# A change to a kernel

A Trainium2 kernel in raw Bass. Each change is traced through the code before it is run; then its result is given, and at the end why.

## The inputs

From the reference program:

~~~python
D_MODEL = 1024
BATCH = 1
SEQ = 1024
DEPTH = 1
MIX_WIDTH = D_MODEL
ATT_WIDTH = MIX_WIDTH // 2
RNN_WIDTH = MIX_WIDTH - ATT_WIDTH
N_ATT_HEADS = 4
ATT_HEAD_DIM = ATT_WIDTH // N_ATT_HEADS
QK_DIM = ATT_HEAD_DIM // 2
N_RNN_BLOCKS = 8
RNN_BLOCK = RNN_WIDTH // N_RNN_BLOCKS
CONV_WIDTH = 4
LRU_C = 8.0
N_GROUPS = 4
EXPERTS_PER_GROUP = 8
N_EXPERTS = N_GROUPS * EXPERTS_PER_GROUP
TOP_K = 2
EXPERT_FF = D_MODEL // 2
Q_BLOCK = 128
MOE_CHUNK = 128
NORM_EPS = 1e-6
HEAD_NORM_EPS = 1e-5
IN_COLS = 3 * ATT_WIDTH + 2 * RNN_WIDTH
kernel_name = 'hymba_diffattn_rglru_hiermoe'
_drawn_inputs = setup_inputs
def setup_inputs(seed: int = 0) -> dict:
    key = jax.random.key(seed)
    ks = jax.random.split(key, 24)
    f32 = jnp.float32
    nrm = lambda k, shape, scale: jax.random.normal(k, shape, f32) * scale
    u = jax.random.uniform(ks[12], (DEPTH, RNN_WIDTH), f32, 0.9, 0.999)
    sa = u ** (1.0 / LRU_C)
    return {
        'x': jax.random.normal(ks[0], (BATCH, SEQ, D_MODEL), f32),
        'mix_norm_w': 1.0 + nrm(ks[1], (DEPTH, D_MODEL), 0.02),
        'w_in': nrm(ks[2], (DEPTH, D_MODEL, IN_COLS), D_MODEL ** -0.5),
        'lambda_q1': nrm(ks[3], (DEPTH, QK_DIM), 0.1),
        'lambda_k1': nrm(ks[4], (DEPTH, QK_DIM), 0.1),
        'lambda_q2': nrm(ks[5], (DEPTH, QK_DIM), 0.1),
        'lambda_k2': nrm(ks[6], (DEPTH, QK_DIM), 0.1),
        'head_norm_w': 1.0 + nrm(ks[7], (DEPTH, ATT_HEAD_DIM), 0.02),
        'conv_w': nrm(ks[8], (DEPTH, CONV_WIDTH, RNN_WIDTH), CONV_WIDTH ** -0.5),
        'conv_b': nrm(ks[9], (DEPTH, RNN_WIDTH), 0.01),
        'w_rgate': nrm(ks[10], (DEPTH, N_RNN_BLOCKS, RNN_BLOCK, RNN_BLOCK), RNN_BLOCK ** -0.5),
        'b_rgate': nrm(ks[11], (DEPTH, RNN_WIDTH), 0.01),
        'w_igate': nrm(ks[13], (DEPTH, N_RNN_BLOCKS, RNN_BLOCK, RNN_BLOCK), RNN_BLOCK ** -0.5),
        'b_igate': nrm(ks[14], (DEPTH, RNN_WIDTH), 0.01),
        'lru_lambda': jnp.log(sa) - jnp.log1p(-sa),
        'w_out': nrm(ks[15], (DEPTH, MIX_WIDTH, D_MODEL), MIX_WIDTH ** -0.5),
        'ffn_norm_w': 1.0 + nrm(ks[16], (DEPTH, D_MODEL), 0.02),
        'w_router_group': nrm(ks[17], (DEPTH, D_MODEL, N_GROUPS), D_MODEL ** -0.5),
        'b_router_group': nrm(ks[18], (DEPTH, N_GROUPS), 0.01),
        'w_router_expert': nrm(ks[19], (DEPTH, D_MODEL, N_EXPERTS), D_MODEL ** -0.5),
        'b_router_expert': nrm(ks[20], (DEPTH, N_EXPERTS), 0.01),
        'w_exp_gate': nrm(ks[21], (DEPTH, N_EXPERTS, D_MODEL, EXPERT_FF), D_MODEL ** -0.5),
        'w_exp_up': nrm(ks[22], (DEPTH, N_EXPERTS, D_MODEL, EXPERT_FF), D_MODEL ** -0.5),
        'w_exp_down': nrm(ks[23], (DEPTH, N_EXPERTS, EXPERT_FF, D_MODEL), EXPERT_FF ** -0.5),
        'final_norm_w': 1.0 + nrm(jax.random.fold_in(key, 99), (D_MODEL,), 0.02),
    }
def setup_inputs(seed=0):
    import zlib
    import numpy as np
    out = dict(_drawn_inputs(seed))
    spreads = {}
    factors = {'lambda_q2': 35.024,
     'b_rgate': 35.199,
     'b_igate': 33.283,
     'b_router_group': 3.235,
     'b_router_expert': 4.45,
     'final_norm_w': 8.156}
    for name, (base, spread) in spreads.items():
        noise = np.random.default_rng([zlib.crc32(name.encode()), seed]).standard_normal(out[name].shape)
        drawn = base * np.exp(spread * noise) if base else spread * noise
        out[name] = __import__('jax').numpy.asarray(drawn.astype(out[name].dtype))
    for name, factor in factors.items():
        out[name] = (out[name] * factor).astype(out[name].dtype)
    return out
~~~

## The kernel

This version passes the check below. Parts that the changes do not touch are left out, as marked.

~~~python
from contextlib import ExitStack
import concourse.bass as bass
from concourse import mybir
P = 128
F32 = mybir.dt.float32
F32R = mybir.dt.float32r
I32 = mybir.dt.int32
U32 = mybir.dt.uint32
ALU = mybir.AluOpType
ACT = mybir.ActivationFunctionType
AX = mybir.AxisListType
SEQ = 1024
D = 1024
KT = D // P
TT = SEQ // P
# ... lines 16 to 18 left out
QK = 64
# ... lines 20 to 33 left out
        self.eng, self.sem, self.n, self.i, self.per, self.mark = eng, sem, 0, None, 0, 0
# ... lines 35 to 57 left out
def project_and_recur(nc, io, persist):
    mixT, qkvT, ident = persist["mixT"], persist["qkvT"], persist["ident"]
    with ExitStack() as ctx:
        sb = lambda name, shape, dt=F32: ctx.enter_context(nc.sbuf_tensor(name, shape, dt))
        sem = lambda name: ctx.enter_context(nc.semaphore(name))
# ... lines 63 to 74 left out
        stat = sb("stat", [P, 3, TT])
# ... lines 76 to 78 left out
        junk, xn_sb, norm_w = tmp[0:2], tmp[2:4], tmp[4]
# ... lines 80 to 82 left out
        norm_w_in = sem("norm_w_in")
# ... lines 84 to 92 left out
        root_ready = sem("root_ready")
# ... lines 94 to 116 left out
        def _(sp):
            for c in range(2):
                sp.dma_start(x_sb(c), io["x"][0][c * P:(c + 1) * P, :]).then_inc(x_in[c], 16)
            sp.dma_start(norm_w[:, :], io["mix_norm_w"][0].partition_broadcast(P)).then_inc(norm_w_in, 16)
# ... lines 121 to 141 left out
        def _(pool):
# ... lines 143 to 148 left out
            for g, src in enumerate((io["w_rgate"], io["w_igate"])):
# ... lines 150 to 158 left out
        def _(act):
            link = Link(act, act_own)
            act.wait_ge(ident0, 3)
            def square(i, c):
                act.wait_ge(x_in[c], i * 16 + 16)
                link(act.activation(junk[c][:, :], x_sb(i * 2 + c), ACT.Square,
                                    accum_out=stat[:, 0, span(i * 2 + c, 1)]))
                act.activation(stat[:, 1, span(i * 2 + c, 1)], stat[:, 0, span(i * 2 + c, 1)], ACT.Sqrt,
                               bias=eps[:, 0:1], scale=1.0 / D).then_inc(root_ready, 1)
            def high(i, c):
                act.wait_ge(turned, i * 2 + (c + 3))
                act.activation(hT_hi[:, :, span(i * 2 * P + c * P, P)],
                               ps_t[c][:, :, :].rearrange("p a (k n) -> p (a k) n", n=P), ACT.Copy).then_inc(hi_out, 1)
            def split_high(n, c):
# ... lines 173 to 175 left out
                act.activation(w_hi[:, c % 2], w_raw[:, c // 2, :, (c % 2) * P:(c % 2 + 1) * P],
                               ACT.Copy).then_inc(w_hi_ready, 1)
            def evacuate(n, dst, c):
                act.wait_ge(proj_done, n + 3)
                act.activation(dst, ps[c % 2][:, :, :].rearrange("p a n -> p (a n)"), ACT.Copy).then_inc(proj_out, 1)
            def gates(i, c):
# ... lines 182 to 188 left out
                act.activation(t_sb[:, :], r_sb[:, :], ACT.Tanh, scale=soft[:, 6, bass.ds(t, 1)]).then_inc(tanh_ready, 1)
                act.activation(a_sb[:, :], r_sb[:, :], ACT.Exp, scale=soft[:, 7, bass.ds(t, 1)]).then_inc(tanh_ready, 1)
# ... lines 191 to 193 left out
            square(0, 0)
            square(0, 1)
            with act.Fori(0, TT // 2 - 1) as i:
                link.loop(i, 2)
                for c in range(2):
                    high(i, c)
                    square(i + 1, c)
# ... lines 201 to 205 left out
            act.activation(soft[:, 2, :], soft[:, 1, :], ACT.Exp, scale=-1.0).then_inc(exp_ready, 1)
# ... lines 207 to 224 left out
            for c in range(4):
                if c < 3:
                    split_high((17 + c, 16 * 5), c + 1)
                if c == 3:
                    act.wait_ge(lru_done, CT + 1)
                    act.activation(q_parts[:, 0], qkvT[:, 0], ACT.Copy).then_inc(hi_out, 1)
                    act.activation(k_parts[:, 0], qkvT[:, 4], ACT.Copy).then_inc(hi_out, 1)
                evacuate(16 + c, qkvT[:, 8 + c], c)
        @block.vector
        def _(dve):
            link = Link(dve, dve_own)
            dve.sem_inc(w_free, 2)
            dve.sem_inc(lru_done, 1)
            def scale(i, c):
                dve.wait_ge(root_ready, i * 2 + (c + 1))
                link(dve.reciprocal(stat[:, 2, span(i * 2 + c, 1)], stat[:, 1, span(i * 2 + c, 1)]))
                dve.wait_ge(turned, i * 2 + (c + 1))
                dve.scalar_tensor_tensor(out=xn_sb[c][:, :], in0=x_sb(i * 2 + c),
                                         scalar=stat[:, 2, span(i * 2 + c, 1)],
                                         in1=norm_w[:, :], op0=ALU.mult, op1=ALU.mult).then_inc(xn_ready, 1)
# ... lines 245 to 249 left out
            dve.wait_ge(norm_w_in, 16)
            scale(0, 0)
            scale(0, 1)
            with dve.Fori(0, TT // 2 - 1) as i:
                link.loop(i, 2)
                for c in range(2):
                    scale(i + 1, c)
                    low(i, c)
            link.end(TT // 2 - 1)
            def split_low(n, c):
# ... lines 260 to 263 left out
                if c % 2 == 1:
                    dve.wait_ge(w_lo_ready, n)
                    dve.sem_inc(w_free, 1)
            def convolve(t):
                x_t = mixT[:, bass.ds(t + 4, 1)].rearrange("p o n -> p (o n)")
                link(dve.tensor_scalar(conv_x[:, :], x_t, chan[:, bass.ds(t + 12, 1)], chan[:, bass.ds(t + 16, 1)],
                                       ALU.mult, ALU.add))
                for back in (1, 2, 3):
                    link(dve.scalar_tensor_tensor(
                        out=conv_x[:, back:], in0=mixT[:, bass.ds(t + 4, 1), 0:SEQ - back].rearrange("p o n -> p (o n)"),
                        scalar=chan[:, bass.ds(t + 4 * (3 - back), 1)],
                        in1=conv_x[:, back:], op0=ALU.mult, op1=ALU.add))
                dve.sem_inc(conv_ready, 1)
            def recur(t):
                dve.wait_ge(tanh_ready, t * 2 + 2)
                link(dve.tensor_tensor(r_sb[:, :], a_sb[:, :], a_sb[:, :], ALU.mult))
                dve.scalar_tensor_tensor(out=t_sb[:, :], in0=r_sb[:, :], scalar=1.0, in1=t_sb[:, :],
                                         op0=ALU.add, op1=ALU.mult).then_inc(ratio_ready, 1)
# ... lines 282 to 284 left out
                link(dve.tensor_tensor_scan(r_sb[:, :], a_sb[:, :], i_sb[:, :], 0.0, ALU.mult, ALU.add))
# ... lines 286 to 299 left out
            link(dve.tensor_scalar(soft[:, 3, :], soft[:, 2, :], 2.0, None, ALU.add))
            link(dve.reciprocal(soft[:, 3, :], soft[:, 3, :]))
# ... lines 302 to 304 left out
            for odd in range(17, 2, -2):
                link(dve.scalar_tensor_tensor(out=soft[:, 5, :], in0=soft[:, 5, :], scalar=1.0 / odd,
                                              in1=soft[:, 4, :], op0=ALU.add, op1=ALU.mult))
            link(dve.scalar_tensor_tensor(out=soft[:, 5, :], in0=soft[:, 5, :], scalar=1.0, in1=soft[:, 3, :],
                                          op0=ALU.add, op1=ALU.mult))
            link(dve.scalar_tensor_tensor(out=soft[:, 5, :], in0=soft[:, 5, :], scalar=2.0, in1=soft[:, 0, :],
                                          op0=ALU.mult, op1=ALU.add))
# ... lines 312 to 330 left out
            for n, parts in enumerate((q_parts, k_parts)):
# ... lines 332 to 334 left out
        def _(pe):
            for free, n in ((turned, 2), (lo_out, 2), (proj_done, 2), (proj_out, 2), (gates_done, 1), (gates_read, 1)):
                pe.sem_inc(free, n)
# ... lines 338 to 380 left out
def attend(nc, io, persist):
    mixT, qkvT, ident, head_ss = (persist[n] for n in ("mixT", "qkvT", "ident", "head_ss"))
    with ExitStack() as ctx:
        sb = lambda name, shape, dt=F32: ctx.enter_context(nc.sbuf_tensor(name, shape, dt))
        sem = lambda name: ctx.enter_context(nc.semaphore(name))
# ... lines 386 to 389 left out
        v_nat = sb("v_nat", [P, HEADS, TT, DH])
        bias8 = sb("bias8", [P, SEQ])
        prob = sb("prob", [P, 4, 2, SEQ])
        attT = sb("attT", [P, 2, SEQ])
        junk = sb("junk", [P, 2, DH])
        lam_in = sb("lam_in", [P, 4, QK])
        lam = sb("lam", [P, 8])
        row_max = sb("row_max", [P, TT, 2])
        neg_max = sb("neg_max", [P, TT, 2])
        row_sum = sb("row_sum", [P, TT, 2])
        inv_sum = sb("inv_sum", [P, TT, 2])
        coef = sb("coef", [P, TT])
        ps_s = [ctx.enter_context(nc.psum_tensor(f"ps_s{c}", [P, SEQ], F32)) for c in range(2)]
        ps_t = ctx.enter_context(nc.psum_tensor("ps_t", [P, SEQ], F32))
        ps_o = [ctx.enter_context(nc.psum_tensor(f"ps_o{n}", [P, HALF], F32)) for n in range(2)]
        lam_loaded = sem("lam_loaded")
        lam_sums = sem("lam_sums")
        lam_exp = sem("lam_exp")
        pool_own = sem("pool_own")
        bias_ready = sem("bias_ready")
        v_ready = sem("v_ready")
        qk_high = sem("qk_high")
        qk_split = sem("qk_split")
        qk_in = [sem(f"qk_in{n}") for n in range(3)]
        scores_done = sem("scores_done")
        scores_read = sem("scores_read")
        max_ready = sem("max_ready")
        exp_done = sem("exp_done")
        att_ready = sem("att_ready")
        turned = sem("turned")
        turned_out = sem("turned_out")
        pv_done = sem("pv_done")
        out_scaled = sem("out_scaled")
        out_squared = sem("out_squared")
        dve_own = sem("dve_own2")
        dve_seen = sem("dve_seen")
        block = ctx.enter_context(nc.Block("attend"))
        loads = [(0, TT // 2, slice(HALF, SEQ), True, True), (1, TT - 1, slice(P, HALF), False, True),
                 (1, TT, slice(0, P), False, True), (2, TT, slice(0, HALF), True, False)]
        dmas = [8, 8, 4]
        width = [(TT - s) * P for s in range(TT)]
        tile_of = [TT - 1 - s for s in range(TT)]
        def pipeline(eng, emit, link=None, per=0):
            for s in range(TT):
                emit(0, s)
            with eng.Fori(1, HEADS - 1) as h:
                if link:
                    link.loop(h - 1, per)
                for s in range(TT):
                    emit(h, s)
            if link:
                link.end(HEADS - 2)
            for s in range(TT):
                emit(HEADS - 1, s)
            for s in range(4):
                emit(HEADS, s)
        def behind(h, s, k):
            head, e = (h, s - k) if s >= k else (h - 1, s - k + TT)
            return None if isinstance(h, int) and not 0 <= head < HEADS else (h * TT + (s - k), head, e)
        def last(h):
            return isinstance(h, int) and h >= HEADS - 1
        def turn_number(h, s):
            return h * (TT + 1) + (s - 1 if s == 0 or isinstance(h, int) and h == HEADS else s)
        def v_number(h):
            return 1 if isinstance(h, int) and h == 0 else h * (TT + 1)
        def tile(tensor, n):
# ... lines 456 to 463 stand in the diff
                    for row in range(2):
                        dst = slice(QK * row, QK * row + QK)
                        if want_k:
                            sp.dma_start(kk[dst, :, c, cols].bitcast(F32), k_parts[src, :, cols].bitcast(F32)
                                         ).then_inc(qk_in[n], 16)
                        if want_q:
                            sp.dma_start(qq[dst, c, cols].bitcast(F32), q_parts[src, row, cols].bitcast(F32)
# ... lines 471 to 476 stand in the diff
                    sp.wait_ge(scores_done, h * TT + (used - TT))
                    arrange(n, cols, want_q, want_k)
            sp.dma_start(qkvT[:, 0:KT], io["w_out"][0].rearrange("(k p) n -> p k n", p=P)).then_inc(persist["wout_in"], 16)
        @block.gpsimd
        def _(pool):
            pool.iota(bias8[:, :], [[8, SEQ]], base=-8 * (SEQ - P), channel_multiplier=-8,
                      allow_small_or_imprecise_dtypes=True).then_inc(pool_own, 1)
            pool.wait_ge(pool_own, 1)
            pool.affine_select(out=bias8[:, :], in_=bias8[:, :], compare_op=ALU.is_ge, fill=-BIG,
                               base=SEQ - P, pattern=[[-1, SEQ]], channel_multiplier=1).then_inc(pool_own, 1)
            pool.wait_ge(pool_own, 2)
            with pool.Fori(0, HEADS) as h:
                pool.wait_ge(scores_read, h * TT + 1)
                pool.sem_inc(pool_own, 1)
                pool.tensor_scalar(bias8[:, :], bias8[:, :], 2.0 ** (-8.0 / HEADS), 1.0,
                                   ALU.mult, ALU.mult).then_inc(bias_ready, 1)
                pool.tensor_copy(vT[:, :], tile(qkvT, h + 8)).then_inc(v_ready, 1)
        @block.scalar
        def _(act):
            act.wait_ge(lam_sums, 2)
            act.activation(lam[:, 2:4], lam[:, 0:2], ACT.Exp).then_inc(lam_exp, 1)
            def split(h):
                act.wait_ge(qk_in[2], h * (16 * dmas[2]))
                act.activation(q_parts[:, 0], tile(qkvT, h), ACT.Copy).then_inc(qk_high, 1)
                act.activation(k_parts[:, 0], tile(qkvT, h + 4), ACT.Copy).then_inc(qk_high, 1)
            def emit(h, s):
                if s == 1 and not (isinstance(h, int) and h == HEADS):
                    act.wait_ge(turned, v_number(h))
                    act.activation(v_nat[:, span(h, 1)].rearrange("p o k n -> p (o k) n"),
                                   ps_t[:, :].rearrange("p (k n) -> p k n", n=P), ACT.Copy).then_inc(turned_out, 1)
                if at := behind(h, s, 2):
                    n, head, e = at
                    act.wait_ge(turned, turn_number(h, s))
                    act.wait_ge(pv_done, n + 1)
                    act.activation(attT[:, e % 2, 0:width[e]], ps_t[:, 0:width[e]], ACT.Copy).then_inc(turned_out, 1)
                if at := behind(h, s, 0):
                    n, head, e = at
                    act.wait_ge(max_ready, n + 1)
                    for c in range(2):
                        ins = act.activation(prob[:, e % 4, c, 0:width[e]], prob[:, e % 4, c, 0:width[e]], ACT.Exp,
                                             bias=neg_max[:, e, c:c + 1], scale=QK ** -0.5,
                                             accum_out=row_sum[:, e, c:c + 1])
                    ins.then_inc(exp_done, 1)
                if s == 2 and not last(h):
                    split(h + 1)
                if at := behind(h, s, 4):
                    n, head, e = at
                    act.wait_ge(out_scaled, n + 1)
                    act.activation(junk[:, e % 2], ps_o[e % 2][:, 0:DH], ACT.Square, scale=inv_sum[:, e, 0:1],
                                   accum_out=head_ss[:, span(head * TT + tile_of[e], 1)]).then_inc(out_squared, 1)
            act.sem_inc(qk_high, 2)
            pipeline(act, emit)
        @block.vector
        def _(dve):
            link = Link(dve, dve_own)
            dve.sem_inc(scores_read, 1)
            dve.wait_ge(lam_loaded, 64)
            for n in range(2):
                dve.tensor_tensor_reduce(lam_in[:, 2 * n, :], lam_in[:, 2 * n, :], lam_in[:, 2 * n + 1, :], 1.0, 0.0,
                                         ALU.mult, ALU.add, lam[:, n:n + 1]).then_inc(lam_sums, 1)
            dve.wait_ge(lam_exp, 1)
            link(dve.tensor_tensor(lam[:, 4:5], lam[:, 3:4], lam[:, 2:3], ALU.subtract))
            link(dve.tensor_scalar(lam[:, 5:6], lam[:, 4:5], -LAM_INIT, None, ALU.add))
            def split(h):
                dve.wait_ge(qk_high, h * 2 + 2)
                dve.tensor_tensor(q_parts[:, 1], tile(qkvT, h), q_parts[:, 0].bitcast(F32), ALU.subtract).then_inc(qk_split, 1)
                dve.tensor_tensor(k_parts[:, 1], tile(qkvT, h + 4), k_parts[:, 0].bitcast(F32), ALU.subtract).then_inc(qk_split, 1)
            def emit(h, s):
                if at := behind(h, s, 0):
                    n, head, e = at
                    if s == 0:
                        dve.wait_ge(bias_ready, h + 1)
                    dve.wait_ge(scores_done, n + 1)
                    dve.sem_inc(dve_seen, 1)
                    b = bias8[:, SEQ - width[e]:SEQ]
                    dve.tensor_tensor_reduce(prob[:, e % 4, 0, 0:width[e]], ps_s[0][:, 0:width[e]], b, 1.0, -3e38,
                                             ALU.add, ALU.max, row_max[:, e, 0:1])
                    link(dve.tensor_tensor_reduce(prob[:, e % 4, 1, 0:width[e]], ps_s[1][:, 0:width[e]], b, 1.0,
                                                  -3e38, ALU.add, ALU.max, row_max[:, e, 1:2]))
                    dve.sem_inc(scores_read, 1)
                    dve.tensor_scalar(neg_max[:, e, :], row_max[:, e, :], -(QK ** -0.5), None,
                                      ALU.mult).then_inc(max_ready, 1)
                if at := behind(h, s, 1):
                    n, head, e = at
                    dve.wait_ge(exp_done, n + 1)
                    link(dve.reciprocal(inv_sum[:, e, :], row_sum[:, e, :]))
                    link(dve.scalar_tensor_tensor(out=coef[:, e:e + 1], in0=row_sum[:, e, 0:1], scalar=lam[:, 5:6],
                                                  in1=inv_sum[:, e, 1:2], op0=ALU.mult, op1=ALU.mult))
                    dve.scalar_tensor_tensor(out=prob[:, e % 4, 0, 0:width[e]], in0=prob[:, e % 4, 1, 0:width[e]],
                                             scalar=coef[:, e:e + 1], in1=prob[:, e % 4, 0, 0:width[e]],
                                             op0=ALU.mult, op1=ALU.add).then_inc(att_ready, 1)
                if s == 2 and not last(h):
                    split(h + 1)
                if at := behind(h, s, 4):
                    n, head, e = at
                    dve.wait_ge(pv_done, n + 3)
                    o = mixT[:, span(head + 4, 1), tile_of[e] * P:tile_of[e] * P + P]
                    dve.tensor_scalar(o.rearrange("p o n -> p (o n)"), ps_o[e % 2][:, 0:DH], inv_sum[:, e, 0:1], None,
                                      ALU.mult).then_inc(out_scaled, 1)
            dve.sem_inc(qk_split, 2)
            pipeline(dve, emit, link, per=3 * TT)
        @block.tensor
        def _(pe):
            for free, n in ((turned_out, 1), (pv_done, 2), (out_squared, 2)):
                pe.sem_inc(free, n)
            for n in range(1, 3):
                pe.sem_inc(qk_in[n], 16 * dmas[n])
            def scores(h, s):
                if s == 0:
                    for n in range(2):
                        pe.wait_ge(qk_in[n], h * (16 * dmas[n]) + 16 * dmas[n])
                if s == TT // 2:
                    pe.wait_ge(qk_in[2], h * (16 * dmas[2]) + 16 * dmas[2])
                pe.wait_ge(scores_read, h * TT + (s + 1))
                qt = slice(tile_of[s] * P, tile_of[s] * P + P)
                for c in range(2):
                    for part in range(2):
                        for lo in range(0, width[s], HALF):
                            cols = slice(lo, min(lo + HALF, width[s]))
                            mm = pe.matmul(ps_s[c][:, cols], qq[:, c, qt], kk[:, part, c, cols], start=part == 0,
                                           stop=part == 1)
                mm.then_inc(scores_done, 1)
            def emit(h, s):
                if behind(h, s, 0):
                    scores(h, s)
                if s == 1 and not (isinstance(h, int) and h == HEADS):
                    pe.wait_ge(turned_out, v_number(h))
                    pe.wait_ge(v_ready, h + 1)
                    for k in range(TT):
                        mm = pe.transpose(ps_t[:, k * P:(k + 1) * P], vT[:, k * P:(k + 1) * P], ident[:, :])
                    mm.then_inc(turned, 1)
                if at := behind(h, s, 2):
                    n, head, e = at
                    pe.wait_ge(att_ready, n + 1)
                    pe.wait_ge(turned_out, turn_number(h, s))
                    for k in range(TT - e):
                        mm = pe.transpose(ps_t[:, k * P:(k + 1) * P], prob[:, e % 4, 0, k * P:(k + 1) * P], ident[:, :])
                    mm.then_inc(turned, 1)
                if at := behind(h, s, 3):
                    n, head, e = at
                    pe.wait_ge(turned_out, (turn_number(h, s - 1) if s else turn_number(h - 1, TT - 1)) + 1)
                    pe.wait_ge(out_squared, n + 1)
                    for k in range(TT - e):
                        mm = pe.matmul(ps_o[e % 2][:, 0:DH], attT[:, e % 2, k * P:(k + 1) * P],
                                       v_nat[:, span(head, 1), k, :].rearrange("p o n -> p (o n)"),
                                       start=k == 0, stop=k == TT - e - 1)
                    mm.then_inc(pv_done, 1)
            pipeline(pe, emit)
def stage(a, b, k):
    n, half, par = a * 2 + (b - k), a + (b - k) // 2, (b - k) % 2
    return None if isinstance(a, int) and not 0 <= n < TT else (n, half, par)
def tile_steps(eng, emit, link=None, per=0):
    for b in (-1, 0, 1):
        emit(0, b)
    with eng.Fori(0, 2) as i:
        if link:
            link.loop(i, per)
        emit(i, 2)
        emit(i, 3)
    if link:
        link.end(2)
    for b in (6, 7, 8, 9):
        emit(0, b)
def need(eng, sem, value):
    if not isinstance(value, int) or value > 0:
        eng.wait_ge(sem, value)
def mix_out(nc, io, persist):
    mixT, ident, head_ss, logits = (persist[n] for n in ("mixT", "ident", "head_ss", "logits"))
    with ExitStack() as ctx:
        sb = lambda name, shape, dt=F32: ctx.enter_context(nc.sbuf_tensor(name, shape, dt))
        sem = lambda name: ctx.enter_context(nc.semaphore(name))
# ... lines 648 to 655 left out
        x2_sb = sb("x2_sb", [P, 2, D])
        norm_w = sb("ffn_w", [P, D])
# ... lines 658 to 661 left out
        stat = sb("stat3", [P, 3, TT])
# ... lines 663 to 680 left out
        root_ready = sem("root3_ready")
# ... lines 682 to 691 left out
        def _(sp):
            sp.dma_start(head_w[:, :], io["head_norm_w"][0].partition_broadcast(P)).then_inc(small_in, 16)
            sp.dma_start(norm_w[:, :], io["ffn_norm_w"][0].partition_broadcast(P)).then_inc(small_in, 16)
            sp.dma_start(w_rt[:, :, 0:NG], io["w_router_group"][0].rearrange("(k p) n -> p k n", p=P)).then_inc(small_in, 16)
            sp.dma_start(w_rt[:, :, NG:], io["w_router_expert"][0].rearrange("(k p) n -> p k n", p=P)).then_inc(small_in, 16)
            sp.dma_start(b_rt[:, 0:NG], io["b_router_group"][0].partition_broadcast(P)).then_inc(small_in, 16)
            sp.dma_start(b_rt[:, NG:], io["b_router_expert"][0].partition_broadcast(P)).then_inc(small_in, 16)
            def emit(a, b):
                if at := stage(a, b, -1):
                    n, half, par = at
                    need(sp, x2_ready, n - 1)
                    sp.dma_start(x_sb[:, par], io["x"][0][span(n * P, P), :]).then_inc(x_in[par], 16)
                if at := stage(a, b, 1):
                    n, half, par = at
                    sp.wait_ge(x2_ready, n + 1)
                    sp.dma_start(persist["x2_d"][span(n * P, P), :], x2_sb[:, par]).then_inc(x2_out[par], 16)
# ... lines 708 to 719 left out
        def _(act):
            link = Link(act, act_own)
            act.wait_ge(eps_set, 2)
            act.activation(head_r[:, :], head_ss[:, :], ACT.Sqrt, bias=eps[:, 0:1], scale=1.0 / DH).then_inc(head_root, 1)
            def emit(a, b):
                if at := stage(a, b, -1):
                    n, half, par = at
                    need(act, y_done, n - 1)
                    act.wait_ge(c_turned, n + 1)
                    act.activation(c_hi[:, par, 0:4], ps_c[par][:, :].rearrange("p (k n) -> p k n", n=P),
                                   ACT.Copy).then_inc(c_high, 1)
                    act.activation(c_hi[:, par, 4:8], mixT[:, 0:4, span(n * P, P)], ACT.Copy).then_inc(c_high, 1)
                if isinstance(a, int) and b == -1:
                    act.wait_ge(persist["wout_in"], 16)
                    for k in k_order:
                        act.activation(wout_hi[:, k], wout_raw[:, k], ACT.Copy).then_inc(wout_high, 1)
                if at := stage(a, b, 0):
                    n, half, par = at
                    act.wait_ge(x2_ready, n + 1)
                    need(act, hn_out[par], half * 32)
                    need(act, hn_turned, n - 1)
                    link(act.activation(hn_sb[:, par], x2_sb[:, par], ACT.Square, accum_out=stat[:, 0, span(n, 1)]))
                    act.activation(stat[:, 1, span(n, 1)], stat[:, 0, span(n, 1)], ACT.Sqrt, bias=eps[:, 1:2],
                                   scale=1.0 / D).then_inc(root_ready, 1)
                if at := stage(a, b, 1):
# ... lines 745 to 747 left out
                    act.activation(hnT[:, par], ps_h[:, :].rearrange("p (k n) -> p k n", n=P), ACT.Copy).then_inc(hnT_ready, 1)
            tile_steps(act, emit, link, 2)
        @block.vector
        def _(dve):
            link = Link(dve, dve_own)
            dve.sem_inc(logits_ready, 1)
            dve.sem_inc(routed, 1)
# ... lines 755 to 757 left out
            link(dve.reciprocal(head_r[:, :], head_r[:, :]))
            def emit(a, b):
                if at := stage(a, b, -1):
                    n, half, par = at
                    need(dve, c_turned, n - 1)
# ... lines 763 to 773 left out
                if isinstance(a, int) and b == -1:
                    for j, k in enumerate(k_order):
# ... lines 776 to 778 left out
                if at := stage(a, b, 0):
# ... lines 780 to 782 left out
                    need(dve, x2_out[par], half * 16)
                    dve.tensor_tensor(x2_sb[:, par], ps_y[par][:, :], x_sb[:, par], ALU.add).then_inc(x2_ready, 1)
                    dve.wait_ge(root_ready, n + 1)
                    link(dve.reciprocal(stat[:, 2, span(n, 1)], stat[:, 1, span(n, 1)]))
                    dve.scalar_tensor_tensor(out=hn_sb[:, par], in0=x2_sb[:, par], scalar=stat[:, 2, span(n, 1)],
                                             in1=norm_w[:, :], op0=ALU.mult, op1=ALU.mult).then_inc(hn_ready, 1)
                if at := stage(a, b, 2):
                    n, half, par = at
                    dve.wait_ge(routed, n + 2)
                    dve.tensor_tensor(logits[:, span(n, 1)].rearrange("p o n -> p (o n)"), ps_c[par][:, 0:NG + NE],
                                      b_rt[:, :], ALU.add).then_inc(logits_ready, 1)
            tile_steps(dve, emit, link, 2)
        @block.tensor
        def _(pe):
# ... lines 797 to 807 left out
            def emit(a, b):
                own = stage(a, b, 0)
                if own:
                    pe.wait_ge(c_split, own[0] + 1)
                    need(pe, x2_ready, own[0] - 1)
                    mix(own[0], own[2], range(KT // 2))
                if at := stage(a, b, -1):
                    n, half, par = at
                    pe.wait_ge(heads_ready, n + 1)
                    need(pe, c_split, n - 1)
                    need(pe, logits_ready, n - 2)
# ... lines 819 to 821 left out
                if at := stage(a, b, 2):
                    n, half, par = at
                    pe.wait_ge(hnT_ready, n + 1)
                    if isinstance(n, int):
                        need(pe, logits_ready, n)
# ... lines 827 to 831 left out
                if at := stage(a, b, 1):
                    n, half, par = at
                    pe.wait_ge(hn_ready, n + 1)
                    need(pe, hnT_ready, n)
# ... lines 836 to 866 left out
def load_gate_up(sp, io, persist, q, e, par):
    for which, name in enumerate(("w_exp_gate", "w_exp_up")):
# ... lines 869 to 873 left out
def route(nc, io, persist):
    logits, gates, extra = (persist[n] for n in ("logits", "gates", "extra"))
    with ExitStack() as ctx:
        sb = lambda name, shape, dt=F32: ctx.enter_context(nc.sbuf_tensor(name, shape, dt))
        sem = lambda name: ctx.enter_context(nc.semaphore(name))
# ... lines 879 to 897 left out
        before = sb("before", [P, NX, NE])
# ... lines 899 to 952 left out
        def _(dve):
# ... lines 954 to 967 left out
            link(dve.tensor_scalar(gcand[:, :, :], gcand[:, :, :], -1.0, BIG, ALU.add, ALU.mult))
            link(dve.tensor_tensor(masked[:, :, :].rearrange("p t (g e) -> p t g e", g=NG),
                                   le.rearrange("p t (g e) -> p t g e", g=NG),
                                   gcand[:, :, :].unsqueeze(3).to_broadcast([P, TT, NG, EPG]), ALU.add))
            first_max(masked[:, :, :], iota_e[:, :, :], cand[:, :, :], idx[:, :], top[:, 0, :], wide_e, hot[:, 0])
            link(dve.scalar_tensor_tensor(out=masked[:, :, :].rearrange("p t e -> p (t e)"),
                                          in0=hot[:, 0].rearrange("p t e -> p (t e)"), scalar=-BIG,
                                          in1=masked[:, :, :].rearrange("p t e -> p (t e)"), op0=ALU.mult, op1=ALU.add))
            first_max(masked[:, :, :], iota_e[:, :, :], cand[:, :, :], idx[:, :], top[:, 1, :], wide_e, hot[:, 1])
            dve.tensor_tensor(diff[:, 0, :], top[:, 1, :], top[:, 0, :], ALU.subtract).then_inc(exp_asked, 1)
            link(dve.tensor_tensor(both[:, :, :], hot[:, 0], hot[:, 1], ALU.add))
            link(dve.memset(cum[:, 0, :], 0.0))
            for t in range(TT):
                link(dve.tensor_tensor(cum[:, t + 1, :], cum[:, t, :], both[:, t, :], ALU.add))
            dve.sem_inc(counts_asked, 1)
            dve.wait_ge(exp_given, 1)
            link(dve.tensor_reduce(gsum[:, :], gexp[:, :, :], AX.X, ALU.add))
            link(dve.reciprocal(gsum[:, :], gsum[:, :]))
            dve.wait_ge(exp_given, 2)
            link(dve.tensor_scalar(diff[:, 2, :], diff[:, 1, :], 1.0, None, ALU.add))
            link(dve.reciprocal(diff[:, 2, :], diff[:, 2, :]))
# ... lines 989 to 994 left out
            for n in range(2, SEQ // P):
                link(dve.scalar_tensor_tensor(out=more[:, :], in0=count, scalar=float(n * P), in1=more[:, :],
                                              op0=ALU.is_gt, op1=ALU.add))
            link(dve.tensor_tensor_scan(upto[:, :], ones[:, 0:NE], more[:, :], 0.0, ALU.mult, ALU.add))
            link(dve.tensor_tensor(base[:, :], upto[:, :], more[:, :], ALU.subtract))
            link(dve.tensor_scalar(base[:, :], base[:, :], float(P), float((NE - 1) * P), ALU.mult, ALU.add))
# ... lines 1001 to 1003 left out
            link(dve.tensor_tensor(slot_e[:, :, :], slot_e[:, :, :], pos[:, 0:TT, :], ALU.add))
            link(dve.tensor_tensor(slot_e[:, :, :], slot_e[:, :, :], per_tile(iota_s[:, :]), ALU.add))
            for which in range(2):
                link(dve.tensor_tensor(cand[:, :, :], slot_e[:, :, :], hot[:, which], ALU.mult))
                link(dve.tensor_reduce(slot_f[:, which, :], cand[:, :, :], AX.X, ALU.add))
# ... lines 1009 to 1020 left out
            link(dve.tensor_reduce(extra_f[:, 0:NX], before[:, :, :], AX.X, ALU.add))
# ... lines 1022 to 1026 left out
            link(dve.tensor_tensor(found[:, 0, :], found[:, 0, :], ps_e[:, 0:CHUNKS], ALU.add))
            link(dve.tensor_scalar(found[:, 1, :], found[:, 0, :], -1.0, None, ALU.add))
# ... lines 1029 to 1042 left out
def experts(nc, io, persist):
# ... lines 1044 to 1047 left out
    with ExitStack() as ctx:
        sb = lambda name, shape, dt=F32: ctx.enter_context(nc.sbuf_tensor(name, shape, dt))
        sem = lambda name: ctx.enter_context(nc.semaphore(name))
# ... lines 1051 to 1075 left out
        def high(act, q, n, r, u, par):
            if n is not None:
                need(act, q.units_done, n - (RING - 1))
            act.activation(two(w_hi, r), raw_unit(u, par), ACT.Copy).then_inc(q.split_high, 1)
# ... lines 1080 to 1087 left out
        def take_entries(pool, copy, ready, n, par, chunk):
            pool.sem_inc(pool_seen, 1)
            pool.tensor_copy(copy[:, par:par + 1], entries[:, span(chunk, 1)]).then_inc(ready, 1)
            pool.wait_ge(ready, n + 1)
            pool.sem_inc(pool_seen, 1)
# ... lines 1093 to 1107 left out
        def x_high(act, q, n, par):
            act.wait_ge(q.x_turned, n + 1)
            act.activation(x_hi[:, par], turned_rows(ps_t[:, :, :]), ACT.Copy).then_inc(q.x_high, 1)
# ... lines 1111 to 1124 left out
        def h_high(act, q, n):
            act.wait_ge(q.h_turned, n + 1)
            act.activation(h_hi[:, :, :], ps_t[:, 0].rearrange("p (f n) -> p f n", n=P), ACT.Copy).then_inc(q.h_high, 1)
# ... lines 1128 to 1133 left out
        def await_y(sp, q, half, par):
            sp.wait_ge(q.y_out[par], half * 16 + 16)
            sp.sem_inc(q.y_free, 1)
# ... lines 1137 to 1198 left out
        def _(act):
            def emit(s, half, par):
                for u in range(UNITS):
                    if u == 1 and has(s):
                        x_high(act, m, s, par)
                    if u == 1 and has(s, 1):
                        act.wait_ge(m.units_done, unit_number(s - 1, KT))
                        need(act, m.h_ready, s - 1)
# ... lines 1207 to 1232 left out
        def _(dve):
            dve.sem_inc(m.y_free, 2)
# ... lines 1235 to 1249 left out
                        low(dve, m, unit_number(s, u), slot(s, u), u, par if u < KT else 1 - par)
            steps(dve, emit)
            take(NE - 1, 1)
            dve.wait_ge(m.y_free, NE + 2)
            def chunk(j):
                x_low(dve, x, j, 0)
                for u in range(UNITS):
                    if u == KT:
                        hidden(dve, x, j, 0)
                        h_low(dve, x, j)
                    low(dve, x, j * UNITS + u, u % RING, u, 0)
                dve.wait_ge(x.units_done, j * UNITS + UNITS)
                take_y(dve, x, 0)
                dve.wait_ge(x.y_free, j + 1)
            more_chunks(dve, chunk)
        @block.tensor
        def _(pe):
            def turn_next(n, half, par):
                pe.wait_ge(m.x_in[par], half * 16 + 16)
                need(pe, m.x_ready, n)
                need(pe, m.h_split, n - 1)
                turn_x(pe, m, par)
            def emit(s, half, par):
                if isinstance(s, int) and s == 0:
                    turn_next(0, 0, 0)
                for u in range(KT):
                    if u == KT // 2 and has(s, 1):
                        turn_h(pe, m, s - 1)
                    if has(s):
                        if u == 0:
                            pe.wait_ge(m.x_ready, s + 1)
                            need(pe, m.h_ready, s - 1)
                        products(pe, m, unit_number(s, u), slot(s, u), gate_up[par], x_hi[:, par, u], x_lo[:, par, u],
                                 u == 0, u == KT - 1)
                if has(s, -1):
                    turn_next(s + 1, half + par, 1 - par)
                if has(s, 1):
                    pe.wait_ge(m.h_split, s)
                    need(pe, m.y_ready, s - 1)
                    for f in range(FT):
                        products(pe, m, unit_number(s, KT + f), slot(s, KT + f), rows_y, h_hi[:, f], h_lo[:, f],
                                 f == 0, f == FT - 1)
            steps(pe, emit)
            pe.wait_ge(m.y_ready, NE)
            def chunk(j):
                pe.wait_ge(x.x_in[0], j * 16 + 16)
                turn_x(pe, x, 0)
                pe.wait_ge(x.x_ready, j + 1)
                for u in range(KT):
                    products(pe, x, j * UNITS + u, u % RING, gate_up[0], x_hi[:, 0, u], x_lo[:, 0, u], u == 0, u == KT - 1)
                turn_h(pe, x, j)
                pe.wait_ge(x.h_split, j + 1)
                for f in range(FT):
                    products(pe, x, j * UNITS + KT + f, (KT + f) % RING, rows_y, h_hi[:, f], h_lo[:, f], f == 0, f == FT - 1)
                pe.wait_ge(x.y_ready, j + 1)
            more_chunks(pe, chunk)
def combine(nc, io, persist, out):
    gates, x2_in, x2_sb = persist["gates"], persist["x2_in"], x2_all(persist)
    with ExitStack() as ctx:
        sb = lambda name, shape, dt=F32: ctx.enter_context(nc.sbuf_tensor(name, shape, dt))
        sem = lambda name: ctx.enter_context(nc.semaphore(name))
        y_sb = sb("y_6", [P, 2, TT, D])
        o_sb = sb("o_6", [P, 2, D])
        norm_w = sb("final_w", [P, D])
        stat = sb("stat6", [P, 3, TT])
        eps = sb("eps6", [P, 1])
        norm_w_in = sem("final_w_in")
# ... lines 1317 to 1322 stand in the diff
        act_own = sem("act_own6")
        dve_own = sem("dve_own6")
        block = ctx.enter_context(nc.Block("combine"))
        @block.sync
        def _(sp):
            for t in range(TT):
                for which in range(2):
                    row = which * SEQ + t * P
                    sp.dma_start(y_sb[:, which, t], persist["y_d"][row:row + P, :]).then_inc(y_in[t], 16)
                if t == 0:
                    sp.dma_start(norm_w[:, :], io["final_norm_w"].partition_broadcast(P)).then_inc(norm_w_in, 16)
            for t in range(TT):
                sp.wait_ge(o_ready, t + 1)
                sp.dma_start(out[0][t * P:(t + 1) * P, :], o_sb[:, t % 2]).then_inc(o_out[t % 2], 16)
            for par in range(2):
                sp.wait_ge(o_out[par], 16 * (TT // 2))
# ... lines 1339 to 1375 stand in the diff
            "ident": ctx.enter_context(nc.sbuf_tensor("ident", [P, P], F32)),
        }
        persist["head_ss"] = ctx.enter_context(nc.sbuf_tensor("head_ss", [P, HEADS * TT], F32))
        persist["logits"] = ctx.enter_context(nc.sbuf_tensor("logits", [P, TT, NG + NE], F32))
        persist["gates"] = ctx.enter_context(nc.sbuf_tensor("gates", [P, 2, TT], F32))
        persist["extra"] = ctx.enter_context(nc.sbuf_tensor("extra", [P, NX + 1], I32))
        persist["x2_d"] = nc.dram_tensor("x2_d", (SEQ, D), F32).ap()
        persist["hn_d"] = nc.dram_tensor("hn_d", (2, SEQ, D), F32).ap()
        persist["y_d"] = nc.dram_tensor("y_d", (2 * SEQ, D), F32).ap()
        persist["entries"] = ctx.enter_context(nc.sbuf_tensor("entries", [P, CHUNKS], I32))
        with nc.sbuf_tensor("mixT", [P, 2 * CT, SEQ], F32) as mixT:
            persist["mixT"] = mixT
            with nc.sbuf_tensor("qkvT", [P, 12, SEQ], F32) as qkvT:
                persist["qkvT"] = qkvT
                persist["wout_in"] = ctx.enter_context(nc.semaphore("wout_in"))
                with nc.sbuf_tensor("q_parts", [P, 2, SEQ], F32R) as q_parts, \
                        nc.sbuf_tensor("k_parts", [P, 2, SEQ], F32R) as k_parts:
                    persist["q_parts"], persist["k_parts"] = q_parts, k_parts
                    project_and_recur(nc, io, persist)
                    attend(nc, io, persist)
                mix_out(nc, io, persist)
        persist["x2_in"] = ctx.enter_context(nc.semaphore("x2_in"))
        with ExitStack() as moe:
            persist["gu_raw"] = moe.enter_context(nc.sbuf_tensor("gu_raw", [P, 2, 2, KT, FF], F32))
            persist["d_raw"] = moe.enter_context(nc.sbuf_tensor("d_raw", [P, 2, FT, D], F32))
            persist["main_sems"] = StepSems(lambda name: moe.enter_context(nc.semaphore(name)), "main", 2)
            route(nc, io, persist)
            experts(nc, io, persist)
            combine(nc, io, persist, out)
_INS = ["x", "mix_norm_w", "w_in", "lambda_q1", "lambda_k1", "lambda_q2", "lambda_k2", "head_norm_w", "conv_w",
        "conv_b", "w_rgate", "b_rgate", "w_igate", "b_igate", "lru_lambda", "w_out", "ffn_norm_w",
        "w_router_group", "b_router_group", "w_router_expert", "b_router_expert", "w_exp_gate", "w_exp_up",
        "w_exp_down", "final_norm_w"]
def kernel(**inputs):
    import numpy as _np
    import concourse.bacc as _bacc
    from concourse.bass_utils import run_bass_kernel_spmd as _run
    nc = _bacc.Bacc("TRN2", target_bir_lowering=False, num_devices=1)
    arrays, io = {}, {}
    for name in _INS:
        a = _np.ascontiguousarray(inputs[name])
        arrays[f"in_{name}"] = a
        io[name] = nc.dram_tensor(f"in_{name}", a.shape, mybir.dt.from_np(a.dtype), kind="ExternalInput").ap()
    out = nc.dram_tensor("out_0", (1, SEQ, D), F32, kind="ExternalOutput").ap()
    build(nc, io, out)
    r = _run(nc, [arrays], core_ids=[0])
    return r.results[0]["out_0"]
~~~

## The check

Each version is built for the chip and then run in the instruction-level simulator with its race detector on. The run must end, and the outputs must be finite and agree with the reference within bounds. A version can fail by a data race, a semaphore race, a deadlock, NaN or inf, wrong values, a read of memory that it has not written, or a refusal by the build. The simulator fills memory that was never written with NaN and refuses most reads of bytes that still belong to an earlier tile. The race detector takes semaphore waits and drains, with what follows from them, as order. Queue order serves between TensorE's matmuls and transposes, except in the row-tile case below; on another engine it does not order a compute instruction's write after an earlier compute instruction's read, whatever the distance. It also counts as data races, when nothing orders them, two engines on one PSUM bank and 32-partition quadrant, reads included; two matmuls from different row tiles of one tiling mode into one bank and quadrant; and two Pool instructions in which different Q7 cores both read or both write the same 16 partitions, the cores being counted from each operand's start partition. A wait on an engine's compute instruction covers its earlier compute instructions. Most reads of SBUF or PSUM bytes last written under another tensor's name are refused, padding included.

## Change 1, to the kernel above

~~~diff
--- before.py
+++ after.py
@@ -456,8 +456,6 @@
             return tensor[:, span(n, 1)].rearrange("p o n -> p (o n)")
         @block.sync
         def _(sp):
-            for n, name in enumerate(("lambda_q1", "lambda_k1", "lambda_q2", "lambda_k2")):
-                sp.dma_start(lam_in[:, n, :], io[name][0].partition_broadcast(P)).then_inc(lam_loaded, 16)
             def arrange(n, cols, want_q, want_k):
                 for c in range(2):
                     src = slice(QK * c, QK * c + QK)
@@ -471,6 +469,8 @@
                                          ).then_inc(qk_in[n], 16)
             sp.wait_ge(qk_split, 2)
             arrange(0, slice(0, SEQ), True, True)
+            for n, name in enumerate(("lambda_q1", "lambda_k1", "lambda_q2", "lambda_k2")):
+                sp.dma_start(lam_in[:, n, :], io[name][0].partition_broadcast(P)).then_inc(lam_loaded, 16)
             with sp.Fori(1, HEADS) as h:
                 sp.wait_ge(qk_split, h * 2 + 2)
                 for n, used, cols, want_q, want_k in loads:
@@ -1317,6 +1317,8 @@
         y_in = [sem(f"y_in{t}") for t in range(TT)]
         o_out = [sem(f"o_out{n}") for n in range(2)]
         eps_set = sem("eps_set6")
+        scaled = sem("scaled")
+        normed = sem("normed")
         sum_ready = sem("sum_ready")
         root_ready = sem("root6_ready")
         o_ready = sem("o_ready")
@@ -1339,37 +1341,42 @@
         @block.gpsimd
         def _(pool):
             pool.memset(eps[:, :], NORM_EPS).then_inc(eps_set, 1)
+            pool.wait_ge(norm_w_in, 16)
+            for t in range(TT):
+                pool.wait_ge(normed, t + 1)
+                need(pool, o_out[t % 2], 16 * (t // 2))
+                pool.tensor_tensor(o_sb[:, t % 2], x2_sb[:, t], norm_w[:, :], ALU.mult).then_inc(o_ready, 1)
         @block.vector
         def _(dve):
             link = Link(dve, dve_own)
-            def add(t):
+            def root(t):
+                dve.wait_ge(root_ready, t + 1)
+                dve.reciprocal(stat[:, 2, t:t + 1], stat[:, 1, t:t + 1]).then_inc(scaled, 1)
+            for t in range(TT):
                 dve.wait_ge(x2_in, 16)
                 dve.wait_ge(y_in[t], 32)
                 link(dve.scalar_tensor_tensor(out=x2_sb[:, t], in0=y_sb[:, 0, t], scalar=gates[:, 0, t:t + 1],
                                               in1=x2_sb[:, t], op0=ALU.mult, op1=ALU.add))
                 dve.scalar_tensor_tensor(out=x2_sb[:, t], in0=y_sb[:, 1, t], scalar=gates[:, 1, t:t + 1],
                                          in1=x2_sb[:, t], op0=ALU.mult, op1=ALU.add).then_inc(sum_ready, 1)
-            def norm(t):
-                dve.wait_ge(root_ready, t + 1)
-                link(dve.reciprocal(stat[:, 2, t:t + 1], stat[:, 1, t:t + 1]))
-                need(dve, o_out[t % 2], 16 * (t // 2))
-                dve.scalar_tensor_tensor(out=o_sb[:, t % 2], in0=x2_sb[:, t], scalar=stat[:, 2, t:t + 1],
-                                         in1=norm_w[:, :], op0=ALU.mult, op1=ALU.mult).then_inc(o_ready, 1)
-            dve.wait_ge(norm_w_in, 16)
-            add(0)
-            for t in range(TT):
-                if t + 1 < TT:
-                    add(t + 1)
-                norm(t)
+                if t:
+                    root(t - 1)
+            root(TT - 1)
         @block.scalar
         def _(act):
             link = Link(act, act_own)
             act.wait_ge(eps_set, 1)
-            for t in range(TT):
+            def square(t):
                 act.wait_ge(sum_ready, t + 1)
                 link(act.activation(y_sb[:, 0, t], x2_sb[:, t], ACT.Square, accum_out=stat[:, 0, t:t + 1]))
                 act.activation(stat[:, 1, t:t + 1], stat[:, 0, t:t + 1], ACT.Sqrt, bias=eps[:, 0:1],
                                scale=1.0 / D).then_inc(root_ready, 1)
+            square(0)
+            for t in range(TT):
+                if t + 1 < TT:
+                    square(t + 1)
+                act.wait_ge(scaled, t + 1)
+                act.activation(x2_sb[:, t], x2_sb[:, t], ACT.Copy, scale=stat[:, 2, t:t + 1]).then_inc(normed, 1)
 def build(nc, io, out):
     with ExitStack() as ctx:
         persist = {
~~~

### Trace

1. The hunks in order.
 - Hunk 1 removes the four `lambda_*` DMAs from the head of `attend`'s SP program. They write `lam_in` and raise `lam_loaded` by 16 each.
 - Hunk 2 puts the same four DMAs after `sp.wait_ge(qk_split, 2)` and `arrange(0, slice(0, SEQ), True, True)`, before the `Fori`.
 - Hunk 3 adds semaphores `scaled` and `normed` in `combine`.
 - Hunk 4 adds Pool waits on `norm_w_in`, `normed`, `o_out` and a `tensor_tensor` into `o_sb`. It reshapes the DVE loop into add plus `root`, which writes `stat[:, 2]` and raises `scaled`. It also reorders ACT, adding an in-place scaled `Copy` on `x2_sb` that raises `normed`.

2. Hunks 1 and 2, SP's program after the change. The first executed instruction is `sp.wait_ge(qk_split, 2)`; `def arrange` emits nothing until it is called. Next come the DMAs of `arrange`, and then the four `lambda` DMAs. So `lam_loaded` can leave 0 only after `qk_split` has reached 2. Which instructions raise `qk_split`, and what stands ahead of them?

3. Writers of `qk_split`. The name is created in `attend` by `qk_split = sem("qk_split")`, so no other phase raises it under that name. In the printed lines only the vector program touches it upward: `dve.sem_inc(qk_split, 2)` just before `pipeline(dve, emit, link, per=3 * TT)`, and the two `.then_inc(qk_split, 1)` in `split(h)`, which `emit` calls from inside the pipeline. ACT raises `qk_high`, with `act.sem_inc(qk_high, 2)`, which is another semaphore. PE primes `turned_out`, `pv_done`, `out_squared` and `qk_in[1..2]`, not `qk_split`.

4. The vector program in execution order, without the function bodies:
 - `dve.sem_inc(scores_read, 1)`
 - `dve.wait_ge(lam_loaded, 64)`
 - two `tensor_tensor_reduce` into `lam[:, 0:2]`, each raising `lam_sums`
 - `dve.wait_ge(lam_exp, 1)`
 - two linked ops on `lam`
 - `dve.sem_inc(qk_split, 2)`
 - the pipeline

 The definitions of `split` and `emit` lie between, but they issue nothing there. The priming increment therefore sits behind the wait for 64 on `lam_loaded`.

5. First trip with numbers. SP holds at `qk_split` = 0, needing 2. DVE holds at `lam_loaded` = 0, needing 64. Each wait is fed solely by an instruction that stands behind the other engine's wait. Before the change, SP issued the four DMAs first, giving 4 × 16 = 64 on `lam_loaded`. DVE then passed, primed `qk_split` to 2, and SP went on. The move turned that chain into a cycle.

6. Can another engine break it? ACT begins with `act.wait_ge(lam_sums, 2)`, raised by DVE after the blocked wait, so it is blocked too. PE primes its counters and then meets `pe.wait_ge(qk_in[0], 64)` for head 0. Only SP's `arrange` raises `qk_in[0]`, and SP is stopped. Pool runs its `iota` and `affine_select` with their waits. In its first `Fori` trip `pool.wait_ge(scores_read, 1)` passes from DVE's increment, so it scales the bias and copies head 0's v. On the next trip it needs `scores_read` at 9, which only DVE's pipeline supplies. No engine frees either party.

7. Could a leftover value serve? A nonzero `lam_loaded` or `qk_split` at the start would be needed. Both semaphores are newly made in `attend`, and the code's counting from 0 (`h * 2 + 2` with a priming of 2) rests on a zero start. The lines omitted in `attend` (386 to 389) stand among the buffer declarations, ahead of the semaphores and engine programs. Nothing printed raises these counts earlier. In this setting an engine's instruction stream is its own, synchronised only through semaphores, as the Trainium skill's big-picture page states; queue order on SP thus pins the DMAs behind the wait.

8. Would the build refuse something in hunk 4 first? The Pool `tensor_tensor` has `x2_sb`, `norm_w` and `o_sb` in SBUF, all F32 of shape [128, 1024]; Pool cannot access PSUM, and none is used. The ACT `Copy` takes a `[P, 1]` scale from `stat`; the skill's ScalarE page allows scale as a per-partition pointer operand. `need` is a module-level function defined before `combine`. No refusal follows from these lines, and only two semaphores are added.

9. Order in `combine`, for completeness. `square(t)` reads `x2_sb[:, t]` and is linked. The `Sqrt` raises `root_ready`, DVE's `root(t)` waits for it and raises `scaled`, and ACT's `Copy` overwrites `x2_sb[:, t]` only after `scaled` reaches t + 1. So the in-place write follows the square's read through a chain of waits.
 - At t = 0 ACT does square 0, square 1, then waits for `scaled` at 1. DVE does add 0, add 1, `root(0)`; add 1 does not need ACT, so no cycle forms there.
 - At t = 7 no further square is issued, and `root(7)` is emitted after the loop.
 - Pool's write to `o_sb[:, 0]` at t = 2 waits for `o_out[0]` at 16, which is the store of t = 0.
 - The removed DVE wait on `norm_w_in` reappears on Pool, the only reader of `norm_w`.

 These lines hold, though execution never reaches them.

10. Weighing. The `combine` rework shows no fault in the printed lines. The move in `attend` gives a cycle of two waits on every schedule: SP needs `qk_split` from DVE, and DVE needs `lam_loaded` from SP. No value is computed past that point, so no output or later race is met first. The forecast is a deadlock in the attention phase.

Verdict before the run: it deadlocks (chance of passing: 2 in 100).

### Result

The version deadlocked.

~~~text
DeadlockException: Deadlock detected!
simulate(): machine quiescent with 12 timeline(s) still parked — deadlock:
  Core 0: DVE waits for SP, SP waits for DVE.
  The program has branches, so an instruction said to be still to come may never run.
  Core 0: DVE is stuck at I-2062 (CustomDveAnt, kernel.py:535): lam_loaded (Sem135) is 0 and must be >= 64. SP I-1656 (DMACopy, kernel.py:473) would add 16, but comes 8 instructions after I-1648, where SP is stuck; 3 more instructions would add to it.
  Core 0: SP is stuck at I-1648 (DMACopy, kernel.py:465): qk_split (Sem142) is 0 and must be >= 2. DVE I-2069 (EventSemaphore, just before kernel.py:552) would add 2, but comes 6 instructions after I-2062, where DVE is stuck; 4 more instructions would add to it.
  Core 0: PL is stuck at I-1721 (EventSemaphore, just before kernel.py:491): scores_read (Sem147) is 1 and must b
~~~

## Trying a fix

Step 5 found this: `lam_loaded` 0 of 64 holds DVE at line 535, `qk_split` 0 of 2 holds SP at line 465. The message ends cut inside Pool's entry. The priming needs no lambda result, so it belongs ahead of DVE's wait; the moved DMAs can stay.

~~~diff
--- before.py
+++ after.py
@@ -531,4 +531,5 @@
             link = Link(dve, dve_own)
             dve.sem_inc(scores_read, 1)
+            dve.sem_inc(qk_split, 2)
             dve.wait_ge(lam_loaded, 64)
             for n in range(2):
@@ -574,5 +575,4 @@
                     dve.tensor_scalar(o.rearrange("p o n -> p (o n)"), ps_o[e % 2][:, 0:DH], inv_sum[:, e, 0:1], None,
                                       ALU.mult).then_inc(out_scaled, 1)
-            dve.sem_inc(qk_split, 2)
             pipeline(dve, emit, link, per=3 * TT)
         @block.tensor
~~~

DVE raises `qk_split` to 2 before it can block, so SP runs `arrange`, then the four DMAs bring `lam_loaded` to 64. The total stays 2, and `split(1)` still raises it only after `scores_done`. One risk is that the priming now precedes DVE's linked waits, so the order behind the earlier phase's split rests on the block boundary. The other is a fault in `combine`, not yet executed: the ACT `Copy` with a tensor scale, or Pool's increments. Both seem small. Chance of passing: 84 in 100.

The patched version passed the check.

The run confirms the forecast: the cycle is gone, and the reworked `combine` passes too (on the simulator; the patched version was not run on a chip). The patch cures the fault. It adds no wait and gives up no part of the change. Its two hunks were tested only together. The forecast's remark on the earlier phase's split leans partly on left-out lines 332 to 334.

## Why change 1 failed

The rule comes from the code: two waits may not each be fed only from behind the other; one of them may be. Before the change, the DVE lines stood as they do in the failing version. What protected them was SP's order: the four DMAs came first, so `lam_loaded` filled with no wait on DVE.

The priming orders no data inside this block: the instructions it moves over touch only `lam_in` and `lam`.

A chip would hang too (not run): each engine follows its own instruction stream, joined to the others only by semaphores, and a DMA's wait is held by its issuing sequencer, as the Trainium skill's DMA page states.

The trace in hindsight. The forecast before the first run was right. Steps 2 to 5 decided it. Step 6 is false in one number: "`pe.wait_ge(qk_in[0], 64)` for head 0". With `dmas = [8, 8, 4]` the wait is 0 × 128 + 16 × 8 = 128. The conclusion stands, since in the printed lines only `arrange` feeds `qk_in[0]`. Its account of Pool's first trip is borne out: Pool is stuck with `scores_read` at 1.

Step 7's doubt about leftover counts is settled: both semaphores read 0. Step 9 found no fault in the reworked `combine`; the failing run stopped before it, and the patched version, which keeps that rework, bears it out on the simulator.

To carry over. When loads are moved behind a wait on their issuing engine, find the increment that meets that wait and check that nothing ahead of it on its own engine waits for those loads, directly or through another engine, priming increments included.
